# A change to a kernel

A Trainium2 kernel in Tile. Each change is traced through the code before it is run; then its result is given, and at the end why.

## The inputs

From the reference program:

~~~python
D_MODEL = 1024
BATCH = 1
SEQ = 512
DEPTH = 1
DEC_BATCH = 8
DEC_SEQ = 4
PAST_LEN = 2048
PAGE_SIZE = 128
RW_HEAD = 64
RW_HEADS = (D_MODEL // 2) // RW_HEAD
RW_WIDTH = RW_HEADS * RW_HEAD
W_LORA = 64
A_LORA = 64
G_LORA = 128
RW_GN_EPS = 64e-5
RW_SHIFT = 3 * RW_WIDTH + W_LORA + A_LORA + G_LORA
NSA_HEAD = 64
NSA_HEADS = (D_MODEL // 2) // NSA_HEAD
NSA_KV = 2
NSA_HPG = NSA_HEADS // NSA_KV
NSA_WIDTH = NSA_HEADS * NSA_HEAD
NSA_KV_COLS = NSA_KV * NSA_HEAD
NSA_SCALE = NSA_HEAD ** -0.5
CMP_STRIDE = 16
CMP_LEN = 2 * CMP_STRIDE
CMP_HID = 128
SEL_BLOCK = 64
SEL_TOPK = 16
WINDOW = 512
Q_BLOCK = 128
D_FF = 2816
N_IN = RW_SHIFT + NSA_WIDTH + 6 * NSA_KV_COLS + 3 * NSA_HEADS + 2 * D_MODEL
ALPHA = (2 * DEPTH) ** 0.25
BETA = (8 * DEPTH) ** -0.25
LN_EPS = 1e-5
NEG_INF = -1e30
BIG = 1e9
kernel_name = 'hybrid_rwkv7_nsa_macaron_deepnorm_step'
~~~

The reference program's inputs, by name, type and shape:

~~~text
x_prompt: float32 [1, 512, 1024]
x_sample: float32 [8, 4, 1024]
c_prompt: float32 [1, 1024]
c_sample: float32 [8, 1024]
cache_kv_cmp: float32 [1, 160, 128, 2, 2, 64]
cache_kv_sel: float32 [1, 160, 128, 2, 2, 64]
state_kv_win: float32 [1, 8, 512, 2, 2, 64]
state_wkv: float32 [1, 8, 8, 64, 64]
state_shift: float32 [1, 8, 1792]
page_table: int32 [8, 16]
w_ada: float32 [1, 1024, 9216]
b_ada: float32 [1, 9216]
ln_g: float32 [1, 3, 1024]
ln_b: float32 [1, 3, 1024]
ffn_w_gate: float32 [1, 2, 1024, 2816]
ffn_w_up: float32 [1, 2, 1024, 2816]
ffn_w_down: float32 [1, 2, 2816, 1024]
w_in: float32 [1, 1024, 5144]
b_in: float32 [1, 5144]
rw_mu: float32 [1, 1792]
rw_w0: float32 [1, 512]
rw_w2: float32 [1, 64, 512]
rw_a0: float32 [1, 512]
rw_a2: float32 [1, 64, 512]
rw_g2: float32 [1, 128, 512]
rw_k_k: float32 [1, 512]
rw_k_a: float32 [1, 512]
rw_r_k: float32 [1, 8, 64]
rw_ln_w: float32 [1, 512]
rw_ln_b: float32 [1, 512]
nsa_phi_pe: float32 [1, 2, 32, 64]
nsa_phi_w1: float32 [1, 2, 32, 64, 128]
nsa_phi_w2: float32 [1, 2, 128, 64]
w_out_a: float32 [1, 512, 1024]
w_out_b: float32 [1, 512, 1024]
w_o: float32 [1, 1024, 1024]
~~~

## The kernel

This version passes the check below. Parts that the changes do not touch are left out, as marked.

~~~python
import math
from contextlib import ExitStack
import numpy as np
import concourse.bass as bass
import concourse.tile as tile
from concourse import mybir
F32 = mybir.dt.float32
F32R = mybir.dt.float32r
I32 = mybir.dt.int32
AF = mybir.ActivationFunctionType
ALU = mybir.AluOpType
AX = mybir.AxisListType
PSUM = bass.MemoryType.PSUM
D = 1024
KT = D // 128
NP = 512
NB = 8
NT = 4
NS = NB * NT
TOK = NP + NS
# ... lines 21 to 25 left out
GT0 = KV0 + 768
MG0 = GT0 + 24
N_PHYS = 160
ALPHA = 2.0 ** 0.25
LN_EPS = 1e-5 / (ALPHA * ALPHA)
GN_EPS = 64e-5
NEG = -1e30
CDEC = math.exp(-0.5)
NSEL = 33
NCMP = 127
RW_LIVE = 3
# ... lines 37 to 42 stand in the diff
C_POOL = (1, 3)
C_POOL0 = ()
W1_ENG = lambda v, g: v
FF_PARTS = [(0, 8), (8, 16), (16, 22)]
def _constants():
    p = np.arange(128)
    c = {}
    c["ident"] = np.eye(128)
    c["ones_d"] = np.full((128, 128), 1.0 / D)
    same64 = (p[:, None] // 64) == (p[None, :] // 64)
# ... lines 53 to 87 left out
    rt = (p % 16) // 4
    new = []
    for r in range(2):
        m = (t32[None, :] // 4 == 4 * r + b4[:, None]) & (t32[None, :] % 4 <= rt[:, None])
        new.append(np.where(m, 0.0, NEG))
    c["newmask"] = np.concatenate(new, 1)
    c["winmask"] = np.where(np.arange(4)[None, :] > rt[:, None], 0.0, NEG)
    c["gsum"] = (p[:, None] // 4 == p[None, :] // 4) * 1.0
    rr = []
    for r in range(2):
        rr.append((q32[:, None] // 4 == 4 * r + b4[None, :]) & (q32[:, None] % 4 == rt[None, :]))
# ... lines 99 to 102 left out
    groups = {"g": ["ident"], "s": ["ones_d"],
# ... lines 104 to 108 left out
    for gname, names in groups.items():
        o0 = o
        for k in names:
            v = np.asarray(c[k], np.float32).reshape(128, -1)
            offs[k] = (gname, o - o0, o - o0 + v.shape[1])
            cols.append(v)
            o += v.shape[1]
# ... lines 116 to 118 left out
def build(tc, I, O, upto=99, dbg=None):
    nc = tc.nc
    V, S, T, G, SY = nc.vector, nc.scalar, nc.tensor, nc.gpsimd, nc.sync
    es = ExitStack()
    def pool(name, bufs=1, space=None, stack=None, side=None):
# ... lines 124 to 139 left out
    def nm(pfx):
        cnt["n"] += 1
        return f"{pfx}_{cnt['n']}"
    def sm(shape=(128, 512), tag="sm"):
# ... lines 144 to 146 left out
    def evict(out, in_):
        cnt["ev"] += 1
        if cnt["ev"] % 2:
            S.copy(out, in_)
        else:
            V.tensor_copy(out, in_)
    def mul(out, a, b):
        V.tensor_tensor(out, a, b, ALU.mult)
# ... lines 155 to 160 left out
    def ts(out, a, s1, s2, o0=ALU.mult, o1=ALU.add):
        V.tensor_scalar(out, a, s1, s2, o0, o1)
    def act(out, in_, f, bias=None, scale=1.0, accum_out=None):
# ... lines 164 to 168 left out
        S.activation(out, in_, f, scale=scale, **kw)
    def dump(name, ap):
        if dbg is not None and name in dbg:
# ... lines 172 to 190 left out
    xT = xp.tile([128, KT, TOK], F32, name="xT")
# ... lines 192 to 208 left out
    def load_raw(src, eng=None):
        raw = wp.tile([128, wn], F32, tag="raw", name=nm("raw"), bufs=4)
        a, b = src.shape[1], src.shape[2]
        v = raw[:, :a * b].rearrange("p (a b) -> p a b", a=a)
        (eng or SY).dma_start(v, src)
        return v
    def split(raw, hl=None):
        a, b = raw.shape[1], raw.shape[2]
# ... lines 217 to 222 left out
        S.copy(hv, raw)
        sub(lv, raw, hv.bitcast(F32))
        return hv, lv
    def load_w(src, hl=None):
        return split(load_raw(src), hl)
    def wview(w, r0, r1, c0, c1):
        return w[r0:r1, c0:c1].rearrange("(k p) n -> p k n", p=128)
    def dense(ps, w, xs, nk, m=128, cut=272):
        hv, lv = w
        cols = [(0, 0, cut), (1, cut, TOK - cut)]
        for k in range(nk):
            xh, xl = xs(k)
            for j, (ww, xx) in enumerate(((hv, xh), (hv, xl), (lv, xh))):
                for h, c0, n in cols:
                    T.matmul(ps[:m, h, :n], ww[:, k, :m], xx[:, c0:c0 + n],
                             start=(k == 0 and j == 0), stop=(k == nk - 1 and j == 2))
    def dense_half(pss, ws, xs, nk, c0, n):
        for k in range(nk):
            xh, xl = xs(k)
            for ps, (hv, lv) in zip(pss, ws):
                for j, (ww, xx) in enumerate(((hv, xh), (hv, xl), (lv, xh))):
                    T.matmul(ps[:, :n], ww[:, k, :], xx[:, c0:c0 + n],
                             start=(k == 0 and j == 0), stop=(k == nk - 1 and j == 2))
    def halves(ps):
        return ps[:, :, 0:272]
    def v272(t):
        return t.rearrange("p (a b) -> p a b", a=2)
# ... lines 250 to 259 left out
    def gather(b):
        raws[b] = []
        for c in range(4):
            graw = p0.tile([128, 1024], F32, tag="graw", name=nm("graw"), bufs=G_BUFS)
            ins = G.indirect_dma_start(out=graw, out_offset=None, in_=ctab,
# ... lines 265 to 272 left out
    for a in range(4):
        (SY if a % 2 else S).dma_start(pt[32 * a:32 * a + 32],
# ... lines 275 to 278 left out
    G.iota(p64i, [[0, 1]], base=0, channel_multiplier=1)
    for a in range(4):
        G.iota(p31i[32 * a:32 * a + 32], [[0, 1]], base=a, channel_multiplier=4)
    V.tensor_scalar(p64i, p64i, 63, None, ALU.bitwise_and)
    V.tensor_scalar(p31i, p31i, 31, None, ALU.bitwise_and)
    V.tensor_scalar(idx, pt, 32, None, ALU.mult)
# ... lines 285 to 288 left out
    ident = C("ident")
    def c_prep(b, c):
# ... lines 291 to 295 left out
        ins = S.copy(xh[:, c], tr)
        (G if c in (C_POOL if b else C_POOL0) else V).tensor_tensor(xl[:, c], tr, xh[:, c].bitcast(F32), ALU.subtract)
# ... lines 298 to 306 left out
    G.memset(peT[:, 32:], 0.0)
    SY.dma_start(peT[:, 0:32], I["phi_pet"])
    pbs = sm()
    for v in range(2):
        for o in range(2):
            if v == 0:
                raw = load_raw(w1t[v, o])
            else:
                with tc.issue_after(first):
                    raw = load_raw(w1t[v, o], G)
            S.copy(w1h[:, v, o], raw)
            W1_ENG(V, G).tensor_tensor(w1l[:, v, o], raw, w1h[:, v, o].bitcast(F32), ALU.subtract)
# ... lines 319 to 325 left out
    for v in range(2):
        T.matmul(pbs[:, 4 * v:4 * v + 4], pbr[:, 128 * v:128 * v + 128],
                 ident.rearrange("p (a b) -> p a b", a=4)[:, :, 0], start=True, stop=True)
    V.tensor_reduce(pebias, pbs[:, 0:8].rearrange("p (v a) -> p v a", v=2), AX.X, ALU.add)
    gather(1)
    def c_mm(b, v, jj):
# ... lines 332 to 336 left out
        for o in range(2):
            for j, (ww, xx) in enumerate(((w1h, xh), (w1l, xh), (w1h, xl))):
# ... lines 339 to 342 left out
    def c_act(b, tile_=c_tile):
        pss = accs.pop(b).rearrange("p o (v g c) -> p o v g c", v=2, g=2)
        hl, ge = (tile_("ge").rearrange("p (v g c) -> p v g c", v=2, g=2) for _ in range(2))
# ... lines 346 to 351 left out
    def c_out(b, ge, tile_=c_tile):
        ps = sm()
# ... lines 354 to 359 left out
        S.dma_start(kcd[:, :, b, :], kv.rearrange("p (v n) -> p v n", v=2))
# ... lines 361 to 380 left out
    V.tensor_scalar(idx8, pt8, 64, None, ALU.mult)
# ... lines 382 to 388 left out
    def rows(dst, r, src, n):
        SY.dma_start(dst[r:r + n, :], src.rearrange("(r p) -> r p", p=128))
# ... lines 391 to 406 left out
    for h in range(2):
        sh_raw = wp.tile([128, D], F32, tag="raw", name=nm("raw"), bufs=4)[:NB, 0:896]
        SY.dma_start(sh_raw, I["state_shift"][0, :, 896 * h:896 * h + 896])
        tps = sm()
        for j in range(7):
            T.transpose(tps[:, j * NB:(j + 1) * NB], sh_raw[:, j * 128:(j + 1) * 128], ident[:NB, :NB])
# ... lines 413 to 416 left out
    tps = sm()
    for k in range(KT):
        T.transpose(tps[:, k * 9:k * 9 + 9], sil[:, k * 128:(k + 1) * 128], ident[:9, :9])
    V.memset(silT, 0.0)
    V.tensor_copy(silT[:, :, 0:9], tps[:, 0:72].rearrange("p (k c) -> p k c", k=KT))
    tps = sm()
    T.transpose(tps[:, 0:120], rv0[0:120, :], ident[:120, :120])
    T.transpose(tps[:, 128:206], rv1[0:78, :], ident[:78, :78])
    V.tensor_copy(pv[:, 0:120], tps[:, 0:120])
    V.tensor_copy(pv[:, 128:206], tps[:, 128:206])
    ts(hpv[:, 0:4], pcol(A0, 4), 0.5, None, ALU.mult, ALU.bypass)
    ts(hpv[:, 4:8], pcol(KA_, 4), 0.5, None, ALU.mult, ALU.bypass)
    ts(hpv[:, 8:12], pcol(KA_, 4), -0.5, 1.0)
    ts(hmg, pcol(BMG, 16), 0.5, None, ALU.mult, ALU.bypass)
    ts(qb8, pcol(BQ, 4), 0.125, None, ALU.mult, ALU.bypass)
    w_ada = I["w_ada"][0]
    def ada(mods, pool_, tag):
        nq = 2 * len(mods)
        hold = {}
        def step(k):
# ... lines 437 to 439 left out
            for i, m in enumerate(mods):
# ... lines 441 to 455 left out
        def finish():
            np_ = 32 * nq
            row = pool_.tile([128, D], F32, tag=tag, name=nm(tag), bufs=4)[:, 0:512]
            S.copy(row[:np_], hold["ps"][:np_])
            ps2 = sm()
            p2v = ps2.rearrange("p (c q n) -> p c q n", c=4, q=4)
            for c in range(4):
                T.transpose(p2v[:, c, 0:nq, :].rearrange("p q n -> p (q n)"), row[:np_, c * 128:(c + 1) * 128],
                            ident[:np_, :np_])
            for i, m in enumerate(mods):
# ... lines 466 to 471 left out
                if m in (2, 5, 8):
                    ts(mv, mv, 1.0, 0.5 / ALPHA, ALU.add, ALU.mult)
        return [lambda k=k: both(k) for k in range(KT + 1)] + [finish]
    def x_in(qt):
        m = 128 if qt < 4 else NS
        xr = wp.tile([128, D], F32, tag="raw", name=nm("raw"), bufs=4)
        src = I["x_prompt"][0, qt * 128:(qt + 1) * 128, :] if qt < 4 else I["x_sample"].rearrange("b t d -> (b t) d")
        SY.dma_start(xr[:m], src)
        for hf in range(2):
            tps = sm()
            for c in range(4):
                k = 4 * hf + c
                T.transpose(tps[:, c * 128:c * 128 + m], xr[:m, k * 128:(k + 1) * 128], ident[:m, :m])
# ... lines 485 to 495 left out
    def new_u():
        return (up.tile([128, KT, TOK], F32R, tag="uh", name=nm("uh")),
                up.tile([128, KT, TOK], F32R, tag="ul", name=nm("ul")))
# ... lines 499 to 519 left out
        for ps, (a, b) in zip(st, parts):
# ... lines 521 to 558 left out
    class LayerNormOut:
        def __init__(self, wk, i):
            self.wk, self.t = wk, {}
            self.gb = [wk.tile([128, D], F32, name=f"lno{j}") for j in range(2)]
            for t, name in zip(self.gb, ("ln_g", "ln_b")):
                src = I[name][0, i]
# ... lines 565 to 685 left out
    def proj_w(c0, n=128, second=None, hl=None):
# ... lines 687 to 736 left out
    def proj(c0, n=128, second=None):
        w = wahead.pop(c0) if c0 in wahead else proj_w(c0, n, second)
        ps = mm()
        dense(ps, w, usrc(u), KT, m=n, cut=256)
# ... lines 741 to 743 left out
        ps = proj(MG0 + s_ * D + n * 128)
        g_ = p_.tile([128, TOK], F32, tag="gst", name=nm("gst"), bufs=3)
        hb = hmg[:, 8 * s_ + n:8 * s_ + n + 1]
        act(v256(g_), pr(ps), AF.Tanh, bias=hb, scale=0.5)
# ... lines 748 to 796 left out
        ps = proj(KV0 + j * 128)
# ... lines 798 to 801 left out
        act(v256(t), pr(ps), AF.Identity, bias=pcol(BKV + j))
# ... lines 803 to 806 left out
    def kv_tok(br):
# ... lines 808 to 810 left out
        for half in range(2):
            tps = sm()
            for q2 in range(2):
                qt = 2 * half + q2
                for e in range(2):
                    T.transpose(tps[:, q2 * 256 + e * 128:q2 * 256 + e * 128 + 128],
                                res[e][:, qt * 128:(qt + 1) * 128], ident)
            evict(tok[:, 2 * half:2 * half + 2, :], tps.rearrange("p (q f) -> p q f", q=2))
        tps = sm()
        for e in range(2):
            T.transpose(tps[:32, e * 128:(e + 1) * 128], res[e][:, NP:], ident)
# ... lines 822 to 831 left out
    G.memset(kcp, 0.0)
    G.memset(vcz, 0.0)
    def prompt_compress(v):
        x2 = ap_.tile([128, 1024], F32, tag="pp", name=nm("x2"), bufs=3)[:, 0:512]
        x2 = x2.rearrange("p (g n j) -> p g n j", g=2, n=32)
        for g in range(2):
            src = kvt[0, v][64 * g:64 * g + 64, 0:NP].rearrange("p (n j e) -> p n j e", n=32, e=2)
            for e in range(2):
                evict(x2[64 * e:64 * e + 64, g], src[:, :, :, e])
        ps = sm()
# ... lines 842 to 852 left out
        ps = sm()
# ... lines 854 to 867 left out
    def gates_proj():
# ... lines 869 to 872 left out
        ps = mm()
        for k2 in range(2):
            for x_ in range(2):
                for h, c0, n in ((0, 0, 256), (1, 256, TOK - 256)):
                    for k4 in range(4):
                        k = 2 * k4 + k2
                        T.matmul(ps[32 * k4:32 * k4 + 32, h, :n], raw[:, k, :], u[x_][:, k, c0:c0 + n].bitcast(F32),
                                 start=(k2 == 0 and x_ == 0), stop=(k2 == 1 and x_ == 1), tile_position=(0, 32 * k4))
        gT = ap_.tile([128, TOK], F32, tag="kvt", name="gT", bufs=3)
        act(v256(gT), pr(ps), AF.Identity, bias=gb_)
# ... lines 883 to 885 left out
        tps = sm()
# ... lines 887 to 896 left out
    def prompt_cmp(qt):
        ps = sm()
# ... lines 899 to 909 left out
        mul(e, e, cv[:, qt, :].unsqueeze(1).to_broadcast([128, 8, 32]))
# ... lines 911 to 913 left out
        mul(st[:, 1, :], st[:, 1, :], gtok[:, qt, :].rearrange("p (h c) -> p h c", c=3)[:, :, 0])
        mul(e, e, st[:, 1, :].unsqueeze(2).to_broadcast([128, 8, 32]))
        return e
    def prompt_cmp_out(qt, e):
        tps = sm()
        for g in range(2):
            T.transpose(tps[:, g * 128:(g + 1) * 128], e[:, 4 * g:4 * g + 4, :].rearrange("p i n -> p (i n)"), ident)
        evict(ptc[:, :, qt * 128:(qt + 1) * 128], tps[:, 0:256].rearrange("p (g q) -> p g q", g=2))
    pps, pts = {}, {}
    def prompt_scores(i, br, qt):
        nk = (qt + 1) * 128
        ps = mm()
# ... lines 926 to 935 left out
        mul(st[:, 2:4], st[:, 2:4], gtok[:, qt, :].rearrange("p (g i c) -> p g i c", g=2, i=4)[:, :, i, br])
        for g in range(2):
            ts(pp[:, g, 0:nk], pp[:, g, 0:nk], st[:, 2 + g:3 + g], None, ALU.mult, ALU.bypass)
        pps[i, br, qt] = pp
    def prompt_transposes(i, br, qt):
        pp = pps.pop((i, br, qt))
        if qt == 0:
            pts[i, br] = [ap_.tile([128, 1664], F32, tag="pT", name=nm("pT"), bufs=2) for _ in range(2)]
        for g in range(2):
            tps = sm()
            for kt in range(qt + 1):
                T.transpose(tps[:, kt * 128:(kt + 1) * 128], pp[:, g, kt * 128:(kt + 1) * 128], ident)
            dst = bass.AP(pts[i, br][g].tensor, qt * 128, [[1664, 128], [384, qt + 1], [1, 128]])
            src = tps.rearrange("p (k q) -> p k q", k=4)[:, 0:qt + 1]
            if g:
                V.tensor_copy(dst, src)
            else:
                S.copy(dst, src)
    def prompt_values(i, br):
# ... lines 955 to 963 left out
        if br == 1:
            S.copy(yb[:, i, 0:NP], acc)
# ... lines 966 to 968 left out
    def rw_proj(j):
        ps = proj(j * 128)
        px = gsp.tile([128, 1 + NP + NB * 5], F32, tag="px", name=nm("px"), bufs=1)
        pxs = px[:, 1 + NP:].rearrange("p (b t) -> p b t", t=5)
        G.memset(px[:, 0:1], 0.0)
        G.tensor_copy(pxs[:, :, 0], shT[:, j, :])
        act(px[:, 1:1 + NP].rearrange("p (a b) -> p a b", a=2), pr(ps), AF.Identity, bias=pcol(BRW + j))
        act(pxs[:, :, 1:5], bt(sa(ps)), AF.Identity, bias=pcol(BRW + j))
        G.tensor_copy(lastc[:, j, 0:1], px[:, NP:NP + 1])
        G.tensor_copy(lastc[:, j, 1:9], pxs[:, :, 4])
        xs = gsp.tile([128, TOK], F32, tag="gst", name=nm("gst"), bufs=3)
        G.tensor_tensor(xs[:, 0:NP], px[:, 0:NP], px[:, 1:1 + NP], ALU.subtract)
        G.tensor_tensor(bt(xs[:, NP:]), pxs[:, :, 0:4], pxs[:, :, 1:5], ALU.subtract)
        stt(xs[:, 0:NP], xs[:, 0:NP], pcol(MU + j), px[:, 1:1 + NP], ALU.mult, ALU.add)
        stt(bt(xs[:, NP:]), bt(xs[:, NP:]), pcol(MU + j), pxs[:, :, 1:5], ALU.mult, ALU.add)
        xdr[j] = dp.tile([128, TOK], F32, name=f"xdr{j}")
# ... lines 985 to 998 left out
    def rows_of(b4):
        return slice(32 * b4, 32 * b4 + 32)
    def raw_of(r, br, c):
        res = []
        for b in range(4 * r, 4 * r + 4):
            t = sp.tile([128, 2 * 256], F32, tag="sraw", name=nm("sraw"), bufs=12)
            if br == 1:
                G.indirect_dma_start(out=t, out_offset=None, in_=seltab,
# ... lines 1007 to 1017 left out
    def samp_cmp(r):
        h = {}
        ps = sm()
# ... lines 1021 to 1030 left out
        ts(pc[:, 1:1 + NCMP], pc[:, 1:1 + NCMP], st[:, 1:2], None, ALU.mult, ALU.bypass)
        h["pc"] = pc
        return h
    def samp_cmp2(r, h):
        pc = h["pc"]
        ps = sm()
# ... lines 1037 to 1044 left out
        for _ in range(2):
# ... lines 1046 to 1048 left out
        ts(h["smk"], sc[:, 0:NSEL], -1.0, NEG, ALU.not_equal, ALU.mult)
        tps = sm()
        T.transpose(tps[:, 0:128], pc[:, 1:129], ident)
# ... lines 1052 to 1061 left out
    def chunk_keys(raws_):
        kks = []
        for pr_ in range(2):
            tps = sm()
            for q in range(4):
                T.transpose(tps[:, q * 128:(q + 1) * 128], raws_[2 * pr_ + q // 2][:, q % 2, 0:128], ident)
# ... lines 1068 to 1071 left out
    def chunk_scores(r, br, c, h, kks):
# ... lines 1073 to 1081 left out
        else:
# ... lines 1083 to 1091 left out
            else:
                S.copy(e, ps[:, 0:256])
# ... lines 1094 to 1102 left out
        if s_["m"] is not None:
            stt(s_["l"], s_["l"], st[:, 2:3], st[:, 1:2], ALU.mult, ALU.add)
# ... lines 1105 to 1107 left out
    def chunk_weights(c, e):
        tps = sm()
        pT = sp.tile([128, 256], F32, tag="spT", name=nm("spT"), bufs=2)
        if c is None:
            T.transpose(tps[:32, 0:128], e, ident)
            evict(pT[:32, 0:128], tps[:32, 0:128])
        else:
            for j in range(2):
                T.transpose(tps[:, j * 128:(j + 1) * 128], e[:, j * 128:(j + 1) * 128], ident)
            evict(pT, tps[:, 0:256])
        return pT
    def chunk_values(r, br, c, h, raws_, st, first_, pT):
# ... lines 1120 to 1130 left out
        else:
            stt(s_["acc"], s_["acc"], st[:, 2:3], acc[:, 0:128], ALU.mult, ALU.add)
    def samp_out(r, h):
        ps = sm()
        T.matmul(ps[:, 0:24], C("grow")[0:32, r * 128:(r + 1) * 128], gts, start=True, stop=True)
        gm = sp.tile([128, 24], F32, tag="gm", name=nm("gm"))
        mul(gm, ps[:, 0:24], C("hmask"))
# ... lines 1138 to 1140 left out
        ts(yr, yr, gr_[:, 0:1], None, ALU.mult, ALU.bypass)
        for br in (1, 2):
            s_ = h[br]
            V.reciprocal(s_["l"], s_["l"])
            mul(gr_[:, br:br + 1], gr_[:, br:br + 1], s_["l"])
            stt(yr, s_["acc"], gr_[:, br:br + 1], yr, ALU.mult, ALU.add)
        tps = sm()
        T.transpose(tps[:, 0:128], yr, ident)
# ... lines 1149 to 1153 left out
    def sample_steps():
# ... lines 1155 to 1162 left out
        for n, un in enumerate(units):
# ... lines 1164 to 1214 left out
    def dense_step(i):
        for c0, _, _ in dense_cols[i:i + 2]:
            if c0 not in wdone:
                wdone.add(c0)
                wahead[c0] = proj_w(c0)
# ... lines 1220 to 1222 left out
    for n, _ in enumerate(prompt_steps()):
        for _ in range(2):
# ... lines 1225 to 1227 left out
    for _ in ss_:
# ... lines 1229 to 1232 left out
    ybh = [ybp.tile([128, 4, TOK], F32R, name=f"ybh{i}") for i in range(2)]
    for i in range(4):
        S.copy(ybh[0][:, i, :], yb[:, i, :])
        sub(ybh[1][:, i, :], yb[:, i, :], ybh[0][:, i, :].bitcast(F32))
    rwp = pool("rwp", stack=sty, side="right")
    xwa = rwp.tile([128, TOK], F32, name="xwa")
# ... lines 1239 to 1246 left out
    tw = rwp.tile([65, TOK], F32, name="tw")
    G.memset(tw[64:65, :], 1.0)
    act(tw[0:64, :], xwa[0:64, :], AF.Tanh)
    sgd = rwp.tile([128, TOK], F32, name="sgd")
    for f in dense_todo:
        f()
    dump("yb", yb)
    sta.close()
    stu.close()
    stw.close()
    yap = pool("yap")
    yah = [yap.tile([128, 4, TOK], F32R, name=f"yah{i}") for i in range(2)]
    str_ = ExitStack()
    wp, wn = pool("wps", stack=str_), 512
    rq = pool("rq", stack=str_)
    rp = pool("rp", stack=str_)
# ... lines 1263 to 1269 stand in the diff
        return rt(shape, "f", NF)
    def late_loads():
        load_consts("t", rp)
        SY.dma_start(sgd, xdr[13])
        SY.dma_start(g2t, I["rw_g2"][0])
        act(sgd, sgd, AF.Tanh, scale=0.5)
        ts(sgd, sgd, 0.5, 0.5)
    def bc(ap, shape):
        return ap.to_broadcast(list(shape))
    def head_sums(mat, src):
        ps = mm()
        for h in range(2):
            T.matmul(ps[:, h, 0:272], mat, src[:, 272 * h:272 * h + 272], start=True, stop=True)
        return ps
    def rw_front(ht, d):
        hs = slice(ht * 128, (ht + 1) * 128)
        xr, xk, xv = ee(), ee(), ee()
        for t, j in ((xk, 4 + ht), (xr, ht), (xv, 8 + ht)):
            SY.dma_start(t, xdr[j])
        sraw = rt([64, NB, 2, 64], "sraw", 2)
# ... lines 1290 to 1293 left out
        sig = rt([128, 5, 128], "sig")
        ps = mm()
# ... lines 1296 to 1304 left out
        ta = ee()
        ps = mm()
        for h in range(2):
            T.matmul(ps[:, h, 0:272], a2t[64:128, hs], xwa[64:128, 272 * h:272 * h + 272], start=True, stop=True)
        act(v272(ta), halves(ps), AF.Tanh, bias=hpv[:, ht:ht + 1], scale=0.5)
        sq = ee()
        act(sq, xk, AF.Square, scale=pcol(KK_ + ht))
        yield
        ps = head_sums(C("blk"), sq)
        rn, y0, kk = ee(), ee(), ee()
        V.tensor_scalar(v272(rn), halves(ps), 1e-24, None, ALU.max)
        act(y0, rn, AF.Abs_reciprocal_sqrt)
        act(sq, y0, AF.Square)
        stt(kk, xk, pcol(KK_ + ht), y0, ALU.mult, ALU.mult)
        yield
        wm1, wc, wi = ee(), ee(), ee()
        for tb in range(2):
# ... lines 1322 to 1325 left out
            for dst, e, sgn in ((wm1, 1, -CDEC), (wc, 0, -CDEC), (wi, 0, CDEC)):
                act(dst[:, tb * 256:(tb + 1) * 256].rearrange("p (t c) -> p t c", t=2), pvw[:, :, e, :], AF.Exp, scale=sgn)
        ps = sm()
        T.matmul(ps[:, 0:64], sig[0:32, 4, :], C("tri4")[0:32, :], start=True, stop=True)
        for dst, e, sgn in ((wm1, 1, -CDEC), (wc, 0, -CDEC), (wi, 0, CDEC)):
            act(dst[:, NP:], ps[:, 32 * e:32 * e + 32], AF.Exp, scale=sgn)
        yield
        km = ee()
        ts(km, ta, hpv[:, 4 + ht:5 + ht], hpv[:, 8 + ht:9 + ht])
        G.tensor_tensor(km, km, xk, ALU.mult)
        mul(rn, rn, sq)
        ts(rn, rn, -0.5, 1.5)
# ... lines 1338 to 1351 stand in the diff
        wce = rt([128, 16], "wce", 2)
        V.tensor_copy(wce[:, 0:8], wc[:, 0:NP].rearrange("p (c t) -> p c t", t=64)[:, :, 63])
        V.tensor_copy(wce[:, 8:16], bt(wc[:, NP:])[:, :, 3])
        tps = sm()
        for b in range(NB):
# ... lines 1357 to 1366 stand in the diff
        bE = rt([128, 4, 2, 2, 64], "bE", 2)
        kt_ = ff([128, 4, 2, 64])
        vt = ff([128, 4, 2, 64])
        at = ff([128, 4, 2, 64])
        btm = ff([128, 4, 2, 64])
# ... lines 1372 to 1393 stand in the diff
        dd = rt([128, 8, 16], "dd")
        V.tensor_reduce(dd, d16.rearrange("p q (b t) -> p q t b", b=4), AX.X, ALU.add)
        x16 = rt([128, 8, 16], "x16", 2)
# ... lines 1397 to 1403 stand in the diff
            for k in range(nk):
                T.matmul(ps[:, k * 128:(k + 1) * 128], sel[:, 4 * k4 + k, :], dd.rearrange("p q t -> p (q t)"),
                         start=True, stop=True)
            for k_ in range(nk):
                k = 4 * k4 + k_
                n = 15 - k
                ab = ps[:, k_ * 128:(k_ + 1) * 128].rearrange("p (q t) -> p q t", t=16)
# ... lines 1411 to 1417 stand in the diff
            bc(C("mX32").unsqueeze(1).unsqueeze(3), [128, 8, 2, 16]))
        x32f = x32.rearrange("p q b t -> p q (b t)")
        t32 = rt([128, 8, 32], "t32", 2)
        V.transpose(t32.rearrange("p q t -> p (q t)"), x32f.rearrange("p q t -> p (q t)"))
        ps = sm()
        for q in range(8):
            cp, h = q // 2, q % 2
            for c2 in range(2):
                P = slice(64 * c2, 64 * c2 + 64)
                T.matmul(ps[P, q * 64:q * 64 + 64], btm[P, cp, h, :], vt[P, cp, h, :], start=True, stop=True)
        S.copy(av[:, :, :, 1, :], ps.rearrange("p (c h i) -> p c h i", c=4, h=2))
        yield
        w1 = rt([128, 8, 32], "w1", 2)
        ps = sm()
        for pg in range(4):
            R = slice(32 * pg, 32 * pg + 32)
# ... lines 1434 to 1437 left out
        mul(w1, ps[:, 0:256].rearrange("p (q t) -> p q t", q=8), bc(C("mW").unsqueeze(1), [128, 8, 32]))
        yield
        ps = sm()
        for pg in range(4):
            R = slice(32 * pg, 32 * pg + 32)
            for q in range(8):
                T.matmul(ps[R, q * 32:q * 32 + 32], w1[R, q, :], x32f[R, q, :], start=True, stop=True,
                         tile_position=(32 * pg, 32 * pg))
        sub(x32f, x32f, ps[:, 0:256].rearrange("p (q t) -> p q t", q=8))
        t32b = rt([128, 8, 32], "t32", 2)
        V.transpose(t32b.rearrange("p q t -> p (q t)"), x32f.rearrange("p q t -> p (q t)"))
        x64 = ff([128, 8, 64])
        for c2 in range(2):
            a, b = 64 * c2, 64 * c2 + 32
# ... lines 1452 to 1458 stand in the diff
        for c2 in range(2):
            a, b = 64 * c2, 64 * c2 + 32
            for q in range(8):
                T.matmul(ps[b:b + 32, q * 32:q * 32 + 32], at8[a:a + 32, q, 32:64], t32b[a:a + 32, q, :],
                         start=True, stop=True, tile_position=(a, b))
            evict(w21[b:b + 32], ps[b:b + 32, 0:256].rearrange("p (q t) -> p q t", q=8))
        yield
        ps = sm()
        for c2 in range(2):
            a, b = 64 * c2, 64 * c2 + 32
# ... lines 1469 to 1475 left out
        ps = mm()
        for q in range(8):
            cp, h = q // 2, q % 2
            for c2 in range(2):
                P = slice(64 * c2, 64 * c2 + 64)
                T.matmul(ps[P, q // 4, (q % 4) * 128:(q % 4 + 1) * 128], x64[P, q, :],
                         av[P, cp, h].rearrange("p e j -> p (e j)"), start=True, stop=True)
# ... lines 1483 to 1488 left out
        ps = mm()
        for cp in range(4):
            for h in range(2):
                for c2 in range(2):
                    P = slice(64 * c2, 64 * c2 + 64)
                    T.matmul(ps[64 * h:64 * h + 64, c2, cp * 128:(cp + 1) * 128], u1[P, 2 * cp + h, :],
                             bE[P, cp, h].rearrange("p e j -> p (e j)"), start=True, stop=True)
        pvw = ps.rearrange("p s (c e t) -> p s c e t", c=4, e=2)
        arv = ar[:, 1, 0:NP].rearrange("p (c s t) -> p c s t", c=4, s=2)
        for c2 in range(2):
            sub(im[:, :, c2, :], bc(C("i64").unsqueeze(1), [128, 4, 64]), pvw[:, c2, :, 0, :])
            sub(rh[:, :, c2, :], arv[:, :, c2, :], pvw[:, c2, :, 1, :])
        yield
        nd = ff([128, 4, 2, 64])
        wcv = wce[:, 0:8].rearrange("p (c s) -> p c s", s=2)
        ps = mm()
        for cp in range(4):
            for h in range(2):
                for c2 in range(2):
                    P = slice(64 * c2, 64 * c2 + 64)
                    o = ps[64 * h:64 * h + 64, c2, cp * 64:(cp + 1) * 64]
                    T.matmul(o, kt_[P, cp, h, :], vt[P, cp, h, :], start=True, stop=False)
                    T.matmul(o, bE[P, cp, h, 0, :], u2[P, 2 * cp + h, :], start=False, stop=True)
        for c2 in range(2):
            mul(nd[:, :, c2, :], ps[:, c2, 0:256].rearrange("p (c i) -> p c i", c=4),
                bc(wcv[:, :, c2:c2 + 1], [128, 4, 64]))
# ... lines 1515 to 1521 left out
        for c in range(1, 8):
            ps = sm()
            for h in range(2):
                H = slice(64 * h, 64 * h + 64)
                T.matmul(ps[H, 0:64], imf[H, c, :], sst[H, c - 1, :], start=True, stop=True)
            stt(sst[:, c, :], ps[:, 0:64], wce[:, c:c + 1], ndf[:, c, :], ALU.mult, ALU.add)
            if c < 5:
                cp = c - 1
                for h in range(2):
                    for c2 in range(2):
                        P = slice(64 * c2, 64 * c2 + 64)
                        o = pso[64 * h:64 * h + 64, c2, cp * 64:(cp + 1) * 64]
                        T.matmul(o, vt[P, cp, h, :], ft[P, cp, h, :], start=True, stop=False)
                        T.matmul(o, u2[P, 2 * cp + h, :], bE[P, cp, h, 1, :], start=False, stop=True)
            if c == 5:
                S.copy(y[:, 0:NP].rearrange("p (c s t) -> p s c t", c=4, s=2),
                       pso[:, :, 0:256].rearrange("p s (c t) -> p s c t", c=4))
            yield
        ps = sm()
        for c in range(1, 8):
            for h in range(2):
                H = slice(64 * h, 64 * h + 64)
                T.matmul(ps[H, c * 64:(c + 1) * 64], sst[H, c - 1, :], rhf[H, c, :], start=True, stop=True)
        add(y[:, 64:NP], y[:, 64:NP], ps[:, 64:])
        yield
        tps = sm()
        T.transpose(tps[:64, 0:128], sst[:, 7, :], ident)
        so = rt([64, 2, 64], "so")
        V.tensor_copy(so, tps[:64, 0:128].rearrange("p (h j) -> p h j", h=2))
# ... lines 1551 to 1572 stand in the diff
        sub(ia, C("i32")[0:64], gg[:, 0, :])
        yield
        ps = sm()
        by_head(lambda h: ps[HT_[h], 0:32], lambda h: gg[HT_[h], 0, :], lambda h: gg[HT_[h], 4, :], 32, 32)
        by_head(lambda h: ps[HT_[h], 32:96], lambda h: gg[HT_[h], 2, :], lambda h: tk[HT_[h], 3, :], 32, 32)
        abv = rt([64, 96], "abv")
        V.tensor_copy(abv, ps[:64, 0:96])
        yield
        ps = sm()
        by_head(lambda h: ps[HT_[h], 0:32], lambda h: abv[HT_[h], 0:32], lambda h: ia[HT_[h], :], 32, 32)
        add(ia, ia, ps[:64, 0:32])
        yield
        ps = sm()
        by_head(lambda h: ps[HF[h], 0:32], lambda h: tk[HT_[h], 0, :], lambda h: ia[HT_[h], :], 32, 64)
        by_head(lambda h: ps[HT_[h], 64:128], lambda h: ia[HT_[h], :], lambda h: abv[HT_[h], 32:96], 32, 32)
        u1T = rt([128, 32], "u1T")
        V.tensor_copy(u1T, ps[:, 0:32])
        u2s = rt([64, 64], "u2s")
        V.tensor_copy(u2s, ps[:64, 64:128])
        yield
        ps = sm()
        for w, lhs in enumerate((u1T, ar[:, 1, NP:])):
            for h in range(2):
                o = 64 * w + 32 * h
                T.matmul(ps[o:o + 32, :], lhs[HF[h]], s0T[HF[h]].rearrange("p b i -> p (b i)"), start=True, stop=True,
                         tile_position=(64 * h, o))
        wide = rt([128, NB, 64], "wide", 2)
        mul(wide, ps.rearrange("p (b i) -> p b i", b=NB), bc(bm.unsqueeze(2), [128, NB, 64]))
        sas = rt([128, 64], "sas")
        V.tensor_reduce(sas, wide.rearrange("p b i -> p i b"), AX.X, ALU.add)
        stt(sas[:64], sas[:64], -1.0, u2s, ALU.mult, ALU.subtract)
        yield
        ps = sm()
        by_head(lambda h: ps[HF[h], 0:32], lambda h: sas[HT_[h]], lambda h: gg[HT_[h], 1, :], 32, 64, stop=False)
        by_head(lambda h: ps[HF[h], 0:32], lambda h: tk[HT_[h], 3, :], lambda h: gg[HT_[h], 3, :], 32, 64, start=False)
        ps2 = sm()
        for h in range(2):
            R = slice(64 + 32 * h, 96 + 32 * h)
            T.matmul(ps2[HF[h], 0:32], sas[R], C("i32")[R], start=True, stop=True, tile_position=(64 + 32 * h, 64 * h))
        S.copy(y[:, NP:], ps[:, 0:32])
        add(y[:, NP:], y[:, NP:], ps2[:, 0:32])
        yield
        wsa = rt([64, NB, 64], "wide", 2)
        wsv = rt([64, NB, 64], "wide", 2)
        G.tensor_tensor(wsa, bc(sas[:64].unsqueeze(1), [64, NB, 64]), bc(bm[:64].unsqueeze(2), [64, NB, 64]), ALU.mult)
        G.tensor_tensor(wsv, bc(tk[:, 3].unsqueeze(1), [64, NB, 64]), bc(bm[:64].unsqueeze(2), [64, NB, 64]), ALU.mult)
        ps = sm()
        for a, w_ in ((1, wsa), (2, wsv)):
            by_head(lambda h: ps[HF[h], :], lambda h: tk[HT_[h], a, :],
                    lambda h: w_[HT_[h]].rearrange("p b i -> p (b i)"), 32, 64, start=(a == 1), stop=(a == 2))
        add(s0T, s0T, ps.rearrange("p (b i) -> p b i", b=NB))
        G.tensor_tensor(s0T, s0T, bc(wce[:, 8:16].unsqueeze(2), [128, NB, 64]), ALU.mult)
        yield
        sos = rt([64, NB, 2, 64], "sraw", 2)
        for hb in range(2):
            tps = sm()
            for b in range(4):
                T.transpose(tps[:64, b * 128:(b + 1) * 128], s0T[:, 4 * hb + b, :], ident)
            S.copy(sos[:, 4 * hb:4 * hb + 4], tps[:64].rearrange("p (b h j) -> p b h j", b=4, h=2))
        for h in range(2):
            SY.dma_start(O["new_wkv_sample"][0, :, 2 * ht + h].rearrange("b i j -> i b j"), sos[:, :, h])
        yield
        bon = ee()
# ... lines 1636 to 1642 stand in the diff
        ps = head_sums(C("blkm"), y)
        sub(v272(y), v272(y), halves(ps))
        sq = ee()
        act(sq, y, AF.Square)
        yield
        ps = head_sums(C("blkm"), sq)
        rs, r2 = ee(), sq
        act(v272(rs), halves(ps), AF.Abs_reciprocal_sqrt, bias=eps_gn)
        act(r2, rs, AF.Square)
        stt(v272(r2), halves(ps), eps_gn, v272(r2), ALU.add, ALU.mult)
        mul(y, y, rs)
        ts(r2, r2, -0.5, 1.5)
        mul(y, y, r2)
        yield
        act(y, y, AF.Identity, bias=pcol(GNB + ht), scale=pcol(GNW + ht))
        G.tensor_tensor(y, y, d["bon"], ALU.add)
        ps = head_sums(g2t[:, ht * 128:(ht + 1) * 128], sgd)
        mul(v272(y), v272(y), halves(ps))
        S.copy(yah[0][:, ht, :], y)
        sub(yah[1][:, ht, :], y, yah[0][:, ht, :].bitcast(F32))
        yield
    def rw_head(ht):
        d = {}
        yield from rw_front(ht, d)
        d["y"] = ee()
        a, b = rw_prompt(ht, d), rw_sample(ht, d)
        live, n = [a, b], 0
        while live:
            for g_ in list(live):
# ... lines 1672 to 1676 left out
    def wob_step(n):
        ps = mm()
# ... lines 1679 to 1682 left out
        g_ = rt([128, TOK], "gst", 2)
        SY.dma_start(g_, gdr[1, n])
        dense(ps, split(raw), lambda k: (ybh[0][:, k, :], ybh[1][:, k, :]), 4)
        stt(v272(g_), v272(g_), 1.0, halves(ps), ALU.add, ALU.mult)
        mbd[n] = dp.tile([128, TOK], F32, name=f"mbd{n}")
# ... lines 1688 to 1690 left out
    wtodo = list(range(KT))
    heads = [rw_head(ht) for ht in range(4)]
    live, age, k = [], {}, 0
    while heads or live:
# ... lines 1695 to 1697 left out
        for g_ in list(live):
# ... lines 1699 to 1711 left out
    for j4 in range(4):
        n = min(4, RW_TILES - 4 * j4)
        tps = sm()
        for j in range(n):
            T.transpose(tps[:9, j * 128:(j + 1) * 128], lastc[:, 4 * j4 + j, :], ident)
# ... lines 1717 to 1721 left out
    xT = xp.tile([128, KT, TOK], F32, name="xT2")
# ... lines 1723 to 1729 left out
    for n in range(KT):
        gate[n], mb[n] = [op.tile([128, TOK], F32, tag=tag, name=f"{tag}{n}", bufs=6) for tag in ("gate", "mb")]
        SY.dma_start(gate[n], gdr[0, n])
        SY.dma_start(mb[n], mbd[n])
        ps = mm()
# ... lines 1735 to 1737 left out
        stt(v272(ga), v272(ga), 1.0, halves(ps), ALU.add, ALU.mult)
        add(ga, ga, mb[n])
        S.copy(u[0][:, n, :], ga)
# ... lines 1741 to 1753 left out
    def w2_slots(n):
        return [[wk.tile([128, 1024], F32R, tag="w2" + c_, name=nm("w2"), bufs=2) for c_ in "hl"] for _ in range(n)]
    sl = [None] * 2 + w2_slots(2)
    early = [[load_w(src, sl.pop(0)) for src in gate_up(1, f)] for f in range(2)]
# ... lines 1758 to 1794 left out
def kernel(**inputs):
# ... lines 1796 to 1799 left out
    def put(name, a):
        arrays[f"in_{name}_dram"] = a
        ins[name] = nc.dram_tensor(f"in_{name}_dram", a.shape, mybir.dt.from_np(a.dtype), kind="ExternalInput").ap()
    for name, a in laid_out(inputs).items():
        put(name, a)
    for name, shape in _OUTS:
        outs[name] = nc.dram_tensor(f"out_{name}_dram", shape, F32, kind="ExternalOutput").ap()
# ... lines 1807 to 1809 left out
    return tuple(r.results[0][f"out_{name}_dram"] for name, _ in _OUTS)
~~~

## The check

Each version is built for the chip and then run in the instruction-level simulator with its race detector on. The run must end, and the outputs must be finite and agree with the reference within bounds. A version can fail by a data race, a semaphore race, a deadlock, NaN or inf, wrong values, a read of memory that it has not written, or a refusal by the build. The simulator fills memory that was never written with NaN and refuses most reads of bytes that still belong to an earlier tile. Tile gives a tile its slot at its first write; tiles of one tag take their slots in the order in which the code first writes them, while other ready work may be reordered; a deadlock over slots is found when the kernel is built.

## Change 1, to the kernel above

~~~diff
--- before.py
+++ after.py
@@ -37,6 +37,7 @@
 RW_LAG = 11
 RW_SAMPLE = 0
 AHEAD = 2
+KZ_ENG = lambda v, g: g
 TR_BUFS = 3
 C_LAST = 3
 G_BUFS = 7
@@ -1263,7 +1264,7 @@
     place_consts("t", rp)
     NE, NF = 14, 12
     def rt(shape, tag, bufs=1, dt=F32):
-        return (rq if tag in ("av", "bE", "wide", "gst", "ar") else rp).tile(list(shape), dt, tag=tag, name=nm(tag), bufs=bufs)
+        return (rq if tag in ("av", "bE", "wide", "gst", "ar", "bz") else rp).tile(list(shape), dt, tag=tag, name=nm(tag), bufs=bufs)
     def ee():
         return rt([128, TOK], "e", NE)
     def ff(shape):
@@ -1338,14 +1339,19 @@
         mul(kk, kk, rn)
         ts(ta, ta, 0.5, 0.5)
         yield
-        ka = ee()
+        bz, kz = (rt([128, 2, TOK], "bz", 4) for _ in range(2))
+        for t in (bz, kz):
+            for h in range(2):
+                G.memset(t[64 * h:64 * h + 64, 1 - h, :], 0.0)
         ar = rt([128, 2, TOK], "ar", 2)
         be = ee()
         G.tensor_tensor(ar[:, 1, :], wc, xr, ALU.mult)
         mul(ar[:, 0, :], wm1, kk)
         mul(be, kk, ta)
-        mul(be, be, wi)
-        G.tensor_tensor(ka, km, wi, ALU.mult)
+        for h in range(2):
+            H = slice(64 * h, 64 * h + 64)
+            mul(bz[H, h, :], be[H], wi[H])
+            KZ_ENG(V, G).tensor_tensor(kz[H, h, :], km[H], wi[H], ALU.mult)
         rk = ee()
         G.tensor_tensor(rk, xr, km, ALU.mult)
         yield
@@ -1357,10 +1363,10 @@
             T.transpose(tps[:, b * 64:(b + 1) * 64], sraw[:, b].rearrange("p h j -> p (h j)"), ident[:64, :64])
         s0T = ff([128, NB, 64])
         S.copy(s0T, tps.rearrange("p (b i) -> p b i", b=NB))
-        d.update(ar=ar, be=be, ka=ka, xv=xv, wce=wce, s0T=s0T, rk=rk)
+        d.update(ar=ar, bz=bz, kz=kz, xv=xv, wce=wce, s0T=s0T, rk=rk)
         yield
     def rw_prompt(ht, d):
-        ar, be, ka, xv, wce, y = (d[k] for k in ("ar", "be", "ka", "xv", "wce", "y"))
+        ar, bz, kz, xv, wce, y = (d[k] for k in ("ar", "bz", "kz", "xv", "wce", "y"))
         mA, mE = C("mA"), C("mE")
         sel = C("sel16").rearrange("p (k q) -> p k q", k=15)
         av = rt([128, 4, 2, 2, 64], "av")
@@ -1372,22 +1378,27 @@
         ft = ff([128, 4, 2, 64])
         def products(lhs, o1_, o2_):
             for h in range(2):
-                H = slice(64 * h, 64 * h + 64)
                 ps = sm()
                 for cp in range(4):
                     for c2 in range(2):
                         c0 = cp * 128 + c2 * 64
-                        T.matmul(ps[64 * c2:64 * c2 + 64, cp * 128:(cp + 1) * 128], lhs[H, c0:c0 + 64],
-                                 ar[H, :, c0:c0 + 64], start=True, stop=True)
+                        T.matmul(ps[64 * c2:64 * c2 + 64, cp * 128:(cp + 1) * 128], lhs[:, h, c0:c0 + 64],
+                                 ar[:, :, c0:c0 + 64], start=True, stop=True)
                 pvw = ps.rearrange("p (c e t) -> p c e t", c=4, e=2)
                 mul(o1_[:, :, h, :], pvw[:, :, 0, :], bc(mA.unsqueeze(1), [128, 4, 64]))
                 mul(o2_[:, :, h, :], pvw[:, :, 1, :], bc(mE.unsqueeze(1), [128, 4, 64]))
         def by_token(src, dst):
             tps = sm()
             for cp in range(4):
-                T.transpose(tps[:, cp * 128:(cp + 1) * 128], src[:, cp * 128:(cp + 1) * 128], ident)
+                c0 = cp * 128
+                if len(src.shape) == 2:
+                    T.transpose(tps[:, c0:c0 + 128], src[:, c0:c0 + 128], ident)
+                else:
+                    for h in range(2):
+                        H = slice(64 * h, 64 * h + 64)
+                        T.transpose(tps[:, c0 + 64 * h:c0 + 64 * h + 64], src[H, h, c0:c0 + 128], ident[H, H])
             S.copy(dst, tps.rearrange("p (c h j) -> p c h j", c=4, h=2))
-        products(be, at, bE[:, :, :, 1, :])
+        products(bz, at, bE[:, :, :, 1, :])
         at8 = at.rearrange("p c h t -> p (c h) t")
         d16 = ff([128, 8, 64])
         mul(d16, at8, bc(C("m16").unsqueeze(1), [128, 8, 64]))
@@ -1397,7 +1408,7 @@
         V.tensor_copy(x16, bc(C("i16").unsqueeze(1), [128, 8, 16]))
         tmp = rt([128, 8, 16], "t16", 2)
         yield
-        products(ka, btm, ft)
+        products(kz, btm, ft)
         for k4 in range(4):
             ps = sm()
             nk = min(4, 15 - 4 * k4)
@@ -1411,7 +1422,7 @@
                 mul(tmp[:, :, 0:n], ab[:, :, k + 1:], bc(x16[:, :, k:k + 1], [128, 8, n]))
                 sub(x16[:, :, k + 1:], x16[:, :, k + 1:], tmp[:, :, 0:n])
             if k4 < 3:
-                by_token(*((ar[:, 0, :], av[:, :, :, 0, :]), (be, bE[:, :, :, 0, :]), (xv, vt))[k4])
+                by_token(*((ar[:, 0, :], av[:, :, :, 0, :]), (bz, bE[:, :, :, 0, :]), (xv, vt))[k4])
             yield
         x32 = rt([128, 8, 2, 16], "x32", 2)
         mul(x32, bc(x16.unsqueeze(2), [128, 8, 2, 16]),
@@ -1452,7 +1463,7 @@
             G.memset(x64[b:b + 32, :, 0:32], 0.0)
             G.tensor_copy(x64[a:a + 32, :, 0:32], x32f[a:a + 32])
             G.tensor_copy(x64[b:b + 32, :, 32:64], x32f[b:b + 32])
-        by_token(ka, kt_)
+        by_token(kz, kt_)
         yield
         w21 = rt([128, 8, 32], "w1", 2)
         ps = sm()
@@ -1551,22 +1562,25 @@
         SY.dma_start(O["new_wkv_prompt"][0, 0, 2 * ht:2 * ht + 2].rearrange("h i j -> i h j"), so)
     def rw_sample(ht, d):
         bm = C("bmask")
-        ar, be, ka, xv, wce, y, s0T = (d[k] for k in ("ar", "be", "ka", "xv", "wce", "y", "s0T"))
+        ar, xv, wce, y, s0T = (d[k] for k in ("ar", "xv", "wce", "y", "s0T"))
         HF = [slice(64 * h, 64 * h + 64) for h in range(2)]
         HT_ = [slice(32 * h, 32 * h + 32) for h in range(2)]
+        al, ro = ([ar[H, e, NP:] for H in HF] for e in range(2))
+        be, ka = ([d[k][H, h, NP:] for h, H in enumerate(HF)] for k in ("bz", "kz"))
+        xv = [xv[H, NP:] for H in HF]
         def by_head(out, lhs, rhs, ko, mo, start=True, stop=True):
             for h in range(2):
                 T.matmul(out(h), lhs(h), rhs(h), start=start, stop=stop, tile_position=(ko * h, mo * h))
         ps = sm()
-        for j, src in enumerate((ar[:, 0, NP:], be[:, NP:], ka[:, NP:], xv[:, NP:])):
-            by_head(lambda h: ps[HT_[h], j * 64:(j + 1) * 64], lambda h: src[HF[h]],
+        for j, src in enumerate((al, be, ka, xv)):
+            by_head(lambda h: ps[HT_[h], j * 64:(j + 1) * 64], lambda h: src[h],
                     lambda h: ident[HF[h], HF[h]], 64, 32)
         tk = rt([64, 4, 64], "tk")
         S.copy(tk, ps[:64, 0:256].rearrange("p (a j) -> p a j", a=4))
         ps = sm()
-        by_head(lambda h: ps[HT_[h], 0:64], lambda h: be[HF[h], NP:], lambda h: ar[HF[h], :, NP:], 64, 32)
-        by_head(lambda h: ps[HT_[h], 64:128], lambda h: ka[HF[h], NP:], lambda h: ar[HF[h], :, NP:], 64, 32)
-        by_head(lambda h: ps[HT_[h], 128:160], lambda h: ar[HF[h], 0, NP:], lambda h: be[HF[h], NP:], 64, 32)
+        by_head(lambda h: ps[HT_[h], 0:64], lambda h: be[h], lambda h: ar[HF[h], :, NP:], 64, 32)
+        by_head(lambda h: ps[HT_[h], 64:128], lambda h: ka[h], lambda h: ar[HF[h], :, NP:], 64, 32)
+        by_head(lambda h: ps[HT_[h], 128:160], lambda h: al[h], lambda h: be[h], 64, 32)
         gg = rt([64, 5, 32], "gg")
         mul(gg.rearrange("p a t -> p (a t)"), ps[:64, 0:160], C("mG4")[0:64])
         ia = rt([64, 32], "ia")
@@ -1636,7 +1650,7 @@
         brk = rt([128, 128], "brk")
         ts(brk, C("blk"), pcol(RK_ + ht), None, ALU.mult, ALU.bypass)
         ps = head_sums(brk, d["rk"])
-        mul(v272(bon), halves(ps), v272(xv))
+        mul(v272(bon), halves(ps), v272(d["xv"]))
         d["bon"] = bon
     def rw_tail(ht, d):
         y = d["y"]
~~~

### Trace

1. The hunks in order.
- `KZ_ENG` is added and picks GpSimd.
- `rt` sends the new tag `"bz"` to pool `rq`.
- `rw_front`: `ka = ee()` goes. `bz` and `kz`, each `[128, 2, TOK]` fp32, tag `"bz"`, 4 slots, get GpSimd memsets on the off-diagonal halves and products on the diagonal halves.
- `d` carries `bz`, `kz` in place of `be`, `ka`.
- `products`: the matmuls contract over 128 partitions, with `lhs[:, h, ...]` and `ar[:, :, ...]`.
- `by_token`: a 3-D source is transposed in two 64-partition pieces per `cp` into one `sm()` tile.
- The calls of `products` and `by_token` pass `bz` and `kz`.
- `rw_sample`: `al`, `ro`, `be`, `ka`, `xv` become per-head lists of sample columns, and `bon` reads `d["xv"]`.

2. Is every byte of `bz` and `kz` written before a read?
- For h=0 the memset covers `t[0:64, 1, :]`. For h=1 it covers `t[64:128, 0, :]`.
- The products write `bz[0:64, 0, :]` and `bz[64:128, 1, :]`, and the same for `kz`.
- The four quarters cover the whole tile over all 544 columns, on every head.
- `be` is written by `mul(be, kk, ta)` before it is read. `km` and `wi` come from earlier lines.
- The inputs of `mul(bz[H, h, :], be[H], wi[H])` both start at partition 64h, so they are in the same quadrant. GpSimd touches SBUF only.
- The neighbouring GpSimd instructions (memsets, `ar[:, 1, :]`, `kz`, `rk`) keep each partition on its own core and do not read each other's output.

No unwritten read arises here.

3. Are the values of `products` unchanged? For h=0, `lhs[:, 0, c0:c0+64]` holds the old `be[0:64]` on partitions 0..63 and zeros on 64..127. The sum over 128 partitions therefore equals the old sum over H. `ar` is finite and fully written (`ar[:, 0, :]`, `ar[:, 1, :]`), so zero times `ar` gives zero. The shapes are K=128, M=64, N=2×64=128, with output `ps[64*c2:+64, cp*128:+128]`. All eight matmuls now use the full row range with `start=True, stop=True`, and the results match.

4. Do the slots suffice? The tag has four slots and each head takes two, so two heads can hold `bz`/`kz` at once, with `RW_LIVE = 3`.
- `ar` has 2 slots, one per head, and is first written in the same segment, so it already limits this stage to two heads.
- `kz` is last read at `by_token(kz, kt_)`, before the `arv` read of `ar`. `bz` is last read at k4=1. The sample reads of both come in the first segment of `rw_sample`.
- Both tiles are thus released no later than `ar`.
- The third head's memsets stand just ahead of `G.tensor_tensor(ar[:, 1, :], ...)`, at nearly the same point of the GpSimd stream where `ar` waited before.

The scheduling loop is left out, but the printed lifetimes add no longer hold than the one on `ar`, so no cycle follows from them.

5. Does the space fit? One tile is 2×544×4 = 4352 bytes per partition, and four slots make 17408 bytes added to `rq`. `NE` stays 14, so nothing is returned. The pool totals depend on left-out lines (`wp`, the constants, the pools still open), so the sum cannot be formed. A refusal for space stays an open possibility that the printed lines do not establish.

6. The new `by_token` branch, run by hand. `tps = sm()` is `[128, 512]` fp32, which is 2 KiB per partition, one bank.
- cp=0, h=0: input `src[0:64, 0, 0:128]` with `ident[0:64, 0:64]`, output `tps[0:128, 0:64]`.
- cp=0, h=1: input `src[64:128, 1, 0:128]` with `ident[64:128, 64:128]`, output `tps[0:128, 64:128]`.
- cp=1: columns 128:192 from partitions 0..63, then 192:256 from partitions 64..127.
- cp=3: columns 384:448, then 448:512.

The layout `(c h j)` matches the old full transpose, and all 512 columns are written before `S.copy(dst, ...)`. As arithmetic it is right.

7. Can two of these transposes write one bank at once?
- The Trainium skill page "TensorE: Matmul & The Clock Gate" states that a transpose is a matmul, and that the row tile position follows the partition where the operands start in SBUF. It adds that matmuls in distinct row groups run concurrently, starting a few nanoseconds apart.
- The h=0 transposes sit on rows 0..63 and the h=1 transposes on rows 64..127, so they are different row tiles.
- Both write all 128 output partitions, that is all four quadrants, of the same bank, back to back, alternating eight times.
- The Trainium skill page "PSUM — Partial Sum Buffer" states that different row tiles must not access one bank at the same time and that software has to synchronise them. Measured, such writes into one bank and quadrant raise the collision error, and disjoint columns do not help.
- Between two TensorE instructions Tile gives queue order only. Queue order fixes start and end order but leaves the two writes overlapping.
- No instruction or wait stands between the h=0 and h=1 transposes, and both use the one `tps`.

The suspicion does not close: this is a PSUM bank conflict.

8. How does this differ from the mixed row tiles already in the kernel?
- In `ps[P, q*64:...]` with `btm[P]`, row tile c2 writes partitions P only, so the two row tiles land in different quadrants.
- In the `u1`/`bE` and `nd` matmuls, row tile c2 writes `ps[..., c2, ...]`, a separate bank per row tile.
- `by_head` pairs row `ko*h` with column `mo*h`, again giving disjoint quadrants.
- The old `products` took a fresh `sm()` per h.

Every printed case separates row tiles by quadrant or by bank. The new transposes are the only ones that share both.

9. `rw_sample`. `al[h]`, `be[h]`, `ka[h]`, `xv[h]` are `[64, 32]` views starting at partition 64h, equal to the old slices, and they agree with `tile_position=(64*h, 32*h)`. The lambdas over `src` are called within the same loop trip. `ro` is unused. `d["xv"]` restores the full tile for `bon`. `ar[:, 1, NP:]` further down still indexes the tile `ar`. These lines compute what they did before.

10. Weighing. The values, coverage and slot lifetimes hold. A lack of space would come first, at the build, but cannot be shown from the printed lines. The conflict in `by_token` is present on every schedule. It is first met in head 0 at k4=1, `by_token(bz, bE[:, :, :, 0, :])`, where row tiles 0 and 64 write the same bank and quadrants with nothing ordering their writes. The version is expected to fail there as a PSUM bank conflict, with a refusal at the build as the second likeliest outcome.

Verdict before the run: it fails with a data race (chance of passing: 17 in 100).

### Result

The version failed with a data race.

~~~text
PsumBankConflict: PSUM bank conflict (core 0): PE WRITE(sm_1553_11498) and the earlier PE WRITE(sm_1553_11498) both use PSUM bank 6, partitions 0-31, and nothing orders them: the earlier instruction is PE instruction #7272 and engine PE is only synchronized with PE instructions through #7267. PSUM collision: two Tensor Engine matmuls from different row tiles (stationary operands at SBUF partitions 0 and 64, tiling mode 64x128) write the same PSUM bank quadrant (partitions 0-127 and 0-127) without ordering. The PE array runs different row tiles of one tiling mode concurrently; on trn2 this is NRT error 1004 (PSUM_COLLISION) at 4 or more fp32 columns per matmul and silently wrong sums at 1-2 columns.
Prior Instruction I-11499 :  PE Matmult wait:S[DVE_49]>=1039 out=[dt.float32@sm_1553_11498_set:[[512, 128], [1, 64]]] in=[dt.float32@cst_g_128_set:[[128, 64], [1, 64]], dt.float32@bz_1514_11310_set:[[1088, 64], [1, 128]]] start_tensor_calc=True stop_tensor_calc=True is_transpose=True tile_size=(64, 128) tile_position=(0, 0) 
Current Instruction I-11500 :  PE Matmult out=[dt.float32@sm_1553_11498_set+64:[[512, 128], [1, 64]]] in=[dt.float32@cst_g_128_set+8256:[[128, 64], [1, 64]], dt.float32@bz_1514_11310_set+70176:[[1088, 64], [1, 128]]] start_tensor_calc=True stop_tensor_calc=True is_transpose=True tile_size=(64, 128) tile_position=(64, 0) 
~~~

## Trying a fix

Step 7 of the trace found this fault. PE instructions I-11499 and I-11500 are the h=0 and h=1 transposes of by_token for cp=0: stationary bz at partitions 0 and 64, columns 0 and +64 of one tile, PSUM bank 6, with PE ordered only through #7267 when #7272 is the earlier one.

~~~diff
--- before.py
+++ after.py
@@ -1396,6 +1396,6 @@
                 else:
                     for h in range(2):
-                        H = slice(64 * h, 64 * h + 64)
-                        T.transpose(tps[:, c0 + 64 * h:c0 + 64 * h + 64], src[H, h, c0:c0 + 128], ident[H, H])
+                        T.matmul(tps[:, c0 + 64 * h:c0 + 64 * h + 64], src[:, h, c0:c0 + 128],
+                                 ident[:, 64 * h:64 * h + 64], start=True, stop=True)
             S.copy(dst, tps.rearrange("p (c h j) -> p c h j", c=4, h=2))
         products(bz, at, bE[:, :, :, 1, :])
~~~

Each matmul now contracts over all 128 partitions, so no two row tiles share the bank. The zero half adds nothing, and columns 64h to 64h+63 of ident pick the same values into the same layout, for bz and kz alike. The build, including space and slots, already succeeded. What remains is rounding in an ordinary fp32 matmul in place of a transpose, and a later fault in rw_sample or in a later head that the stop hid; both look unlikely. Chance of passing: 90 in 100.

The patched version passed the check.

The pass confirms that full-row matmuls into `tps` remove the conflict and that values, space and slots hold in the simulator; the patched version was not run on a chip. The patch cures the fault and adds no wait. `by_token` still reads `bz` and `kz`, as the change wanted. It gives up the 64-row transposes: their values now go through ordinary fp32 matmuls that also contract over the zero half.

## Why change 1 failed

Different row tiles of one tiling mode must not write one bank quadrant unsynchronised: the message gives the rule, and the Trainium skill page "PSUM — Partial Sum Buffer" states the same. The passing kernel transposed `src[:, cp * 128:(cp + 1) * 128]` with the full `ident`, so it used one row tile. With 64 fp32 columns per write, a trn2 chip would raise error 1004 by both sources (not run).

The trace in hindsight. Step 7 decided it. Steps 4 and 5 rested on left-out lines; the version built, so the 17408 bytes fit and no slot deadlock arose. The patched version passed, which bears out the values of steps 3 and 9 and the layout of step 6.

Two steps hold a false sentence, and neither decided the result. Step 2 says the GpSimd instructions "keep each partition on its own core". The cores are counted from the operand's start partition, so the memsets and `kz` products on partitions 64..127 run on other cores than the full-width `ar[:, 1, :]` and `rk` lines use for those partitions.

Step 8 says every printed case separates row tiles by quadrant or by bank, and that only the new transposes share both. In `rw_sample`, `ps[HF[h], 0:32]` at h=0 (row tile 0, partitions 0..63) and `ps[HT_[h], 64:128]` at h=1 (row tile 32, partitions 32..63) share one `sm()` bank and partitions 32..63, in the passing kernel too. Their outputs are 64 and 32 partitions wide, and the message states its rule for row tiles of one tiling mode.

To carry over. When a change splits a transpose or matmul into pieces whose operands start at different SBUF partitions, list the bank and output partitions of each piece. Pieces from different row tiles of one tiling mode that share a bank and a quadrant can collide even on disjoint columns, unless something orders the two writes.
